# A change to a kernel

A Trainium2 kernel in Tile. Each change is traced through the code before it is run; then its result is given, and at the end why.

## The inputs

From the reference program:

~~~python
D_MODEL = 1024
BATCH = 1
SEQ = 256
DEPTH = 1
GRID_W = 64
CTX_LEN = 256
MIX_WIDTH = D_MODEL // 2
HEAD_DIM = 64
GQA_HEADS = MIX_WIDTH // HEAD_DIM
GQA_KV_HEADS = GQA_HEADS // 4
NA_HEADS = MIX_WIDTH // HEAD_DIM
NA_WIN_ROWS = 8
NA_WIN_COLS = 16
FOURIER_WIDTH = MIX_WIDTH
FOURIER_GROUPS = 4
FOURIER_GROUP_DIM = FOURIER_WIDTH // FOURIER_GROUPS
CONV_WIDTH = MIX_WIDTH
CONV_KERNEL = 31
N_BRANCHES = 4
N_EXPERTS = 16
N_EXPERT_GROUPS = 4
EXPERTS_PER_GROUP = N_EXPERTS // N_EXPERT_GROUPS
TOP_K = 2
EXPERT_FF = D_MODEL // 2
Q_BLOCK = 128
ROPE_THETA = 10000.0
EPS = 1e-6
ATTN_SCALE = HEAD_DIM ** -0.5
GQA_Q_WIDTH = GQA_HEADS * HEAD_DIM
GQA_KV_WIDTH = GQA_KV_HEADS * HEAD_DIM
NA_WIDTH = NA_HEADS * HEAD_DIM
PROJ_SIZES = (GQA_Q_WIDTH, GQA_KV_WIDTH, GQA_KV_WIDTH, NA_WIDTH, NA_WIDTH, NA_WIDTH,
              FOURIER_WIDTH, 2 * CONV_WIDTH, N_BRANCHES * D_MODEL)
PROJ_SPLITS = tuple(int(v) for v in np.cumsum(PROJ_SIZES)[:-1])
def setup_inputs(seed: int = 0) -> dict:
    key = jax.random.key(seed)
    ks = jax.random.split(key, 22)
    D = D_MODEL
    def nrm(k, shape, std):
        return jax.random.normal(k, shape, jnp.float32) * std
    return {
        "x": nrm(ks[0], (BATCH, SEQ, D), 1.0),
        "c": nrm(ks[1], (BATCH, D), 1.0),
        "ctx": nrm(ks[2], (BATCH, CTX_LEN, D), 1.0),
        "c_ctx": nrm(ks[3], (D,), 1.0),
        "w_mod": nrm(ks[4], (DEPTH, D, 6 * D), 0.5 * D ** -0.5),
        "b_mod": nrm(ks[5], (DEPTH, 6 * D), 0.02),
        "norm1_g": 1.0 + nrm(ks[6], (DEPTH, D), 0.02),
        "norm2_g": 1.0 + nrm(ks[7], (DEPTH, D), 0.02),
        "w_in": nrm(ks[8], (DEPTH, D, IN_WIDTH), D ** -0.5),
        "q_norm_g": 1.0 + nrm(ks[9], (DEPTH, HEAD_DIM), 0.02),
        "k_norm_g": 1.0 + nrm(ks[10], (DEPTH, HEAD_DIM), 0.02),
        "na_rpb": nrm(ks[11], (DEPTH, NA_HEADS, 2 * NA_WIN_ROWS - 1, 2 * NA_WIN_COLS - 1), 0.02),
        "conv_w": nrm(ks[12], (DEPTH, CONV_KERNEL, CONV_WIDTH), CONV_KERNEL ** -0.5),
        "conv_b": nrm(ks[13], (DEPTH, CONV_WIDTH), 0.01),
        "conv_norm_g": 1.0 + nrm(ks[14], (DEPTH, CONV_WIDTH), 0.02),
        "w_branch": nrm(ks[15], (DEPTH, N_BRANCHES, MIX_WIDTH, D), MIX_WIDTH ** -0.5),
        "w_out": nrm(ks[16], (DEPTH, D, D), D ** -0.5),
        "w_router": nrm(ks[17], (D, N_EXPERTS), D ** -0.5),
        "router_bias": nrm(ks[18], (N_EXPERTS,), 0.01),
        "w_expert_gu": nrm(ks[19], (DEPTH, N_EXPERTS, D, 2 * EXPERT_FF), D ** -0.5),
        "w_expert_down": nrm(ks[20], (DEPTH, N_EXPERTS, EXPERT_FF, D), EXPERT_FF ** -0.5),
        "final_norm_g": 1.0 + nrm(ks[21], (D,), 0.02),
    }
def setup_inputs(seed=0):
    import zlib
    import numpy as np
    out = dict(_drawn_inputs(seed))
    spreads = {}
    factors = {'norm1_g': 5.516,
     'q_norm_g': 5.938,
     'k_norm_g': 8.0,
     'na_rpb': 64.0,
     'conv_b': 28.343,
     'conv_norm_g': 38.879,
     'final_norm_g': 7.511,
     'norm2_g': 7.797,
     'router_bias': 3.606}
    for name, (base, spread) in spreads.items():
        noise = np.random.default_rng([zlib.crc32(name.encode()), seed]).standard_normal(out[name].shape)
        drawn = base * np.exp(spread * noise) if base else spread * noise
        out[name] = __import__('jax').numpy.asarray(drawn.astype(out[name].dtype))
    for name, factor in factors.items():
        out[name] = (out[name] * factor).astype(out[name].dtype)
    return out
~~~

## The kernel

This version passes the check below. Parts that the changes do not touch are left out, as marked.

~~~python
from contextlib import ExitStack
import numpy as np
import concourse.bass as bass
import concourse.tile as tile
from concourse import mybir
from concourse._compat import with_exitstack
F32 = mybir.dt.float32
F32R = mybir.dt.float32r
I32 = mybir.dt.int32
BF16 = mybir.dt.bfloat16
AF = mybir.ActivationFunctionType
ALU = mybir.AluOpType
AX = mybir.AxisListType
ET = mybir.EngineType
PSUM = bass.MemoryType.PSUM
P = 128
D = 1024
S = 256
NK = D // P
NT = S // P
# ... lines 21 to 25 left out
NE = 16
FF = 512
CAP = 64
# ... lines 29 to 35 left out
for _n, _w in (
    ("cc", 16), ("n1g", 8), ("n2g", 8), ("ident", 128), ("iota", CAP), ("mhalf", 2), ("slot", 4), ("rep", 128), ("blk4", 4),
    ("pow2", 48), ("bm", 48),
    ("convw", 4 * KC), ("convb", 4), ("convg", 4), ("ones", 128), ("tri", 128), ("ropec", 128), ("ropes", 128), ("qg", 64),
    ("qgs", 64), ("kg", 64), ("kgs", 64), ("wr", 128), ("rb8", 32), ("low4", 128),
):
# ... lines 42 to 47 stand in the diff
    V, SC, G, PE = nc.vector, nc.scalar, nc.gpsimd, nc.tensor
    def dump(name, ap):
        if dbg is not None and name in dbg:
            nc.gpsimd.dma_start(dbg[name], ap)
    N_W, N_H = 4, 9
    cp = ctx.enter_context(tc.tile_pool(name="cp", bufs=1))
    small = ctx.enter_context(tc.tile_pool(name="small", bufs=4))
# ... lines 55 to 62 left out
    def mm_t(name):
        return pt("mm", name)
    def sc_t(name):
        return pt("sc", name)
    def tr_t(name):
        return pt("tr", name)
# ... lines 69 to 75 left out
    ident = pks("ident")
    mhalf = pks("mhalf")
    ones = pks("ones")
    xs = cp.tile([P, NT, D], F32, name="xs")
# ... lines 80 to 86 left out
    def rstd_of(dst, ssum, n, cols):
        G.tensor_scalar(dst, ssum, 1.0 / n, EPS, op0=ALU.mult, op1=ALU.add)
        G.tensor_tensor(dst, dst, mhalf[:, 0:1].to_broadcast([P, cols]) if cols > 2 else mhalf[:, :cols], op=ALU.pow)
    rp = ctx.enter_context(tc.tile_pool(name="rp", bufs=1))
# ... lines 91 to 105 left out
    def t4(name, shape, dt=F32):
# ... lines 107 to 109 left out
    def t2(name, shape=(P, 512), dt=F32, tag="t2", bufs=7):
# ... lines 111 to 118 left out
    SC.activation(cth, cc, AF.Tanh, scale=0.5)
    csil = mp.tile([P, NK, 32], F32, name="csil")
    V.memset(csil, 0.0)
    V.scalar_tensor_tensor(cth, cth, 1.0, cc, op0=ALU.add, op1=ALU.mult)
    V.tensor_scalar_mul(csil[:, :, 0:2], cth, 0.5)
    bm = pks("bm").rearrange("p (s j b) -> p s j b", s=3, j=4)
    def mod_set(s, out):
# ... lines 126 to 134 left out
        for h in range(2):
            (V.tensor_copy if h else SC.copy)(m[:, 256 * h : 256 * h + 256], acc[:, 256 * h : 256 * h + 256])
        t = tr_t(f"mt_{s}")
        for b in range(4):
            PE.transpose(t[:, 128 * b : 128 * (b + 1)], m[:, 128 * b : 128 * (b + 1)], ident)
        mt = small.tile([P, 4, 4, 2], F32, name=f"mc_{s}", tag="mc", bufs=2)
        V.tensor_tensor(mt.rearrange("p j b r -> p b j r"), t.rearrange("p (b j r) -> p b j r", b=4, j=4)[:, :, :, 0:2],
                        bm[:, s].rearrange("p j b -> p b j").unsqueeze(3).to_broadcast([P, 4, 4, 2]), op=ALU.add)
        out.append(mt)
    def mod_sums(i, res):
        acc = mp.tile([P, D], F32, name=f"acc{i}", tag="macc", bufs=1)
        for k2 in range(NK // 2):
            wm = wp.tile([P, 2, D], F32, tag="w", name=f"wv{i}_{k2}")
            nc.sync.dma_start(wm, A["w_mod"][2 * P * k2 : 2 * P * (k2 + 1), D * i : D * (i + 1)]
                              .rearrange("(k p) n -> p k n", p=P))
            for k in (2 * k2, 2 * k2 + 1):
                for j in range(2):
                    s = slice(512 * j, 512 * j + 512)
                    if k == 0:
                        V.tensor_scalar_mul(acc[:, s], wm[:, k % 2, s], csil[:, k, 0:1])
                    else:
                        V.scalar_tensor_tensor(acc[:, s], wm[:, k % 2, s], csil[:, k, 0:1], acc[:, s],
                                               op0=ALU.mult, op1=ALU.add)
                yield
        res.append(acc)
    def mod_cols(i, dst):
        res = []
# ... lines 162 to 168 stand in the diff
        ssum = small.tile([P, NT], F32, name=f"ss{name}", tag="ss")
        for t in range(NT):
            SC.activation(xT[:, 1024 * t : 1024 * (t + 1)], src[:, t, :], AF.Square, accum_out=ssum[:, t : t + 1])
        rstd = small.tile([P, NT], F32, name=f"rs{name}", tag="rs")
        rstd_of(rstd, ssum, D, NT)
        for t in range(NT):
            V.tensor_scalar_mul(dst[:, t, :], src[:, t, :], rstd[:, t : t + 1])
        for kk in range(4):
            tp = tr_t(f"xtr{name}{kk}")
            for k2 in range(2):
                for t in range(NT):
                    PE.transpose(tp[:, 256 * k2 + 128 * t : 256 * k2 + 128 * (t + 1)],
                                 dst[:, t, (2 * kk + k2) * P : (2 * kk + k2 + 1) * P], ident)
            (SC.copy if kk % 2 else V.tensor_copy)(xT[:, 512 * kk : 512 * (kk + 1)], tp)
        return xT.rearrange("p (k t) -> p k t", k=NK)
    H = []
    def modulated(xT, r, name):
        hi = big(f"hhi{name}", F32R).rearrange("p (k t) -> p k t", k=NK)
        lo = big(f"hlo{name}", F32R).rearrange("p (k t) -> p k t", k=NK)
        for k in range(NK):
            f = xT[:, k, :]
            if k % 2 == 0:
                V.tensor_scalar(f, f, a1[:, k, r : r + 1], sh1[:, k, r : r + 1], op0=ALU.mult, op1=ALU.add)
            else:
                SC.activation(f, f, AF.Identity, scale=a1[:, k, r : r + 1], bias=sh1[:, k, r : r + 1])
# ... lines 194 to 215 left out
    def stream(src, kt, name, sub=V.tensor_tensor):
# ... lines 217 to 227 left out
    def product(src, kt, targets, name, ws=None):
# ... lines 229 to 243 left out
    def in_cols(c0, name, kind, rs=(0,), ws=None):
# ... lines 245 to 261 left out
    def rest_of_mod():
        yield from mod_cols(4, a2)
        V.scalar_tensor_tensor(a2, a2, 1.0, pks("n2g"), op0=ALU.add, op1=ALU.mult)
        yield from mod_cols(3, sh2)
        wr = pks("wr").rearrange("p (k e) -> p k e", k=NK)
        V.tensor_tensor(wr2, wr, a2.unsqueeze(2).to_broadcast([P, NK, NE]), op=ALU.mult)
# ... lines 268 to 272 left out
        res = []
# ... lines 274 to 293 left out
        V.tensor_tensor(dst, src, tmp, op=ALU.add)
# ... lines 295 to 297 left out
        V.tensor_reduce(dst, sq, axis=AX.X, op=ALU.add)
        rstd_of(dst, dst, HD, nh)
    def split(hi, lo, src, scale=None):
        if scale is None:
            SC.copy(hi, src)
            V.tensor_sub(lo, src, hi.bitcast(F32))
        else:
            SC.activation(hi, src, AF.Copy, scale=scale)
            V.scalar_tensor_tensor(lo, src, scale, hi.bitcast(F32), op0=ALU.mult, op1=ALU.subtract)
    def stacked(dst, lower, upper, eng):
        for h in range(2):
            own, other = slice(64 * h, 64 * h + 64), slice(64 - 64 * h, 128 - 64 * h)
            eng[0](dst(h)[own], lower[own])
            eng[1](dst(h)[other], upper[own])
    qG = big("qG", F32R).rearrange("p (g i q) -> p g i q", g=2, i=4)
# ... lines 313 to 317 left out
    for t in range(NT):
        qq = t2(f"qq{t}", (P, NH, HD))
        for c in range(2):
            SC.copy(qq[:, 4 * c : 4 * c + 4, :], gq[c][:, 256 * t : 256 * t + 256].rearrange("p (h d) -> p h d", h=4))
        head_rstd(qs[:, t, :], qq, NH, f"q{t}")
        G.tensor_scalar_mul(qs[:, t, :], qs[:, t, :], HD ** -0.5)
# ... lines 324 to 326 left out
        tp = tr_t(f"qtr{t}")
        for i in range(4):
            PE.transpose(tp[:, 128 * i : 128 * (i + 1)], qr[:, i].rearrange("p g d -> p (g d)"), ident)
        qhl = [t2(f"q{v}{t}", (P, 4, P), F32R, "st", 2) for v in "hl"]
        split(*qhl, tp.rearrange("p (i q) -> p i q", i=4))
# ... lines 332 to 338 stand in the diff
        for t in range(NT):
            kt = 2 * r + t
            acc = gkv[r][:, 256 * t : 256 * t + 256]
            SC.copy(vg[:, kt, :], acc[:, 128:256])
            kk = bp.tile([P, 2, HD], F32, name=f"kk{kt}", tag="kk", bufs=2)
            SC.copy(kk, acc[:, :128].rearrange("p (h d) -> p h d", h=2))
            kr = small.tile([P, 2], F32, name=f"kr{kt}", tag="kr")
            head_rstd(kr, kk, 2, f"k{kt}")
            kn = bp.tile([P, 2, HD], F32, name=f"kn{kt}", tag="kn", bufs=2)
            for h in range(2):
                V.tensor_scalar_mul(kk[:, h, :], kk[:, h, :], kr[:, h : h + 1])
            if r == 0:
                rope(kn, kk, "k", t, 2)
            else:
                V.tensor_tensor(kn, kk, pks("kg").unsqueeze(1).to_broadcast([P, 2, HD]), op=ALU.mult)
# ... lines 354 to 360 stand in the diff
    G.memset(zp[:, :, 0 : KC // 2], 0.0)
    G.memset(zp[:, :, KC // 2 + S :], 0.0)
    tb = t4("tb", (P, CT, S))
    for c in range(2):
        acc, = in_cols(3328 + 256 * c, f"cb{c}", ch_major)
        SC.activation(tb[:, 2 * c : 2 * c + 2, :], halves(acc), AF.Tanh, scale=0.5)
    cv = t4("cv", (P, CT, S))
    convw = pks("convw").rearrange("p (c k) -> p c k", c=CT)
    for c in range(2):
        acc, = in_cols(2816 + 256 * c, f"ca{c}", ch_major)
        V.scalar_tensor_tensor(zp[:, 2 * c : 2 * c + 2, KC // 2 : KC // 2 + S], tb[:, 2 * c : 2 * c + 2, :], 1.0,
                               halves(acc), op0=ALU.add, op1=ALU.mult)
    def conv_taps():
        for ct in range(CT):
            V.tensor_scalar_mul(cv[:, ct, :], zp[:, ct, 0:S], convw[:, ct, 0:1])
            for j in range(1, KC):
                V.scalar_tensor_tensor(cv[:, ct, :], zp[:, ct, j : j + S], convw[:, ct, j : j + 1], cv[:, ct, :],
                                       op0=ALU.mult, op1=ALU.add)
                yield
            V.tensor_scalar(cv[:, ct, :], cv[:, ct, :], 0.5, pks("convb")[:, ct : ct + 1], op0=ALU.mult, op1=ALU.add)
    taps = conv_taps()
    aside.append((1, 0, 4, taps))
    def attention(name, q_of, k_of, v_of, scale_of, bias, y):
        yhi, ylo = y
        for m in range(NH // 2):
# ... lines 386 to 416 left out
            for t in range(NT):
                for kt in range(4):
                    for hh in range(2):
                        PE.matmul(o[64 * hh : 64 * hh + 64, 128 * t : 128 * t + 128], v_of(2 * m + hh, kt),
                                  PTs[hh][t][:, 128 * kt : 128 * kt + 128], start=(kt == 0), stop=(kt == 3))
            split(yhi[:, m, :], ylo[:, m, :], o[:, :S])
# ... lines 423 to 426 left out
    for c in range(2):
        accs = in_cols(1280 + 256 * c, f"nk{c}", ch_major, (0, 1))
        for r in range(2):
            m, s = slice(2 * c, 2 * c + 2), slice(256 * r, 256 * r + 256)
            khl = [t2(f"nk{v}{c}{r}", (P, 2, S), F32R, "st", 2) for v in "hl"]
            split(*khl, halves(accs[r]))
            stacked(lambda h: kTn[h][:, m, s], *khl, (SC.copy, SC.copy))
    vn = big("vn").rearrange("p (k c) -> p k c", k=4)
    for c in range(2):
        accs = in_cols(1792 + 256 * c, f"nv{c}", tok_major, (0, 1))
        for r in range(2):
            SC.copy(vn[:, 2 * r : 2 * r + 2, 256 * c : 256 * c + 256], halves(accs[r]))
    def half(h, i):
# ... lines 440 to 447 stand in the diff
    qN = big("qN", F32R).rearrange("p (h m q) -> p h m q", h=2, m=4)
    qNl = t4("qNl", (P, 4, S), F32R)
    for c in range(2):
        acc, = in_cols(768 + 256 * c, f"nq{c}", ch_major)
        m = slice(2 * c, 2 * c + 2)
        qh = t2(f"nqh{c}", (P, 2, S), F32R, "st", 2)
        split(qh, qNl[:, m, :], halves(acc), HD ** -0.5)
        stacked(lambda h: qN[:, h, m, :], qh, qh, (SC.copy, SC.copy))
    uf = t4("uf", (P, NT, MIX))
    for c in range(2):
        acc, = in_cols(2304 + 256 * c, f"fu{c}", tok_major)
        SC.copy(uf[:, :, 256 * c : 256 * c + 256], halves(acc))
    y1 = new_y(1)
    attention("n",
              lambda h, t, i: (qNl[half(h % 2, 1)] if i else qN[:, h % 2])[:, h // 2, 128 * t : 128 * t + 128],
              lambda h, i: kTn[h % 2][half(h % 2, i), h // 2, :],
              lambda h, kt: vn[:, kt, 64 * h : 64 * h + 64],
# ... lines 465 to 490 left out
    def conv_post():
# ... lines 492 to 498 left out
        for t in range(NT):
            for ct in range(CT):
                PE.matmul(ss[:, 2 * t : 2 * t + 2], sq[:, 256 * ct + 128 * t : 256 * ct + 128 * t + 128],
                          ones[:, 0:2], start=(ct == 0), stop=(ct == CT - 1))
        rs = small.tile([P, NT], F32, name="crs", tag="rs")
        V.tensor_copy(rs, ss[:, 0:4].rearrange("p (t r) -> p t r", r=2)[:, :, 0])
        rstd_of(rs, rs, MIX, NT)
        bc = tr_t("cbc")
        for t in range(NT):
            PE.matmul(bc[:, 128 * t : 128 * t + 128], rs[:, t : t + 1].to_broadcast([P, P]), ident,
                      start=True, stop=True)
        hg = small.tile([P, CT], F32, name="chg", tag="chg", bufs=1)
        G.tensor_scalar_mul(hg, pks("convg"), 0.5)
        V.tensor_tensor(cv, cv, bc[:, :S].unsqueeze(1).to_broadcast([P, CT, S]), op=ALU.mult)
        for ct in range(CT):
            SC.activation(th[:, ct, :], cv[:, ct, :], AF.Tanh, scale=hg[:, ct : ct + 1])
            V.scalar_tensor_tensor(cv[:, ct, :], th[:, ct, :], 1.0, cv[:, ct, :], op0=ALU.add, op1=ALU.mult)
            split(y[0][:, ct, :], y[1][:, ct, :], cv[:, ct, :], hg[:, ct : ct + 1])
        dump("y3", y[0].bitcast(F32))
        return y
    units = "hhhh22222hhhwwww"
    pools = dict(h=(hp, "h"), w=(wp, "w"))
    n_units = [0]
    W = {}
# ... lines 523 to 529 stand in the diff
            pair, r = divmod(n_units[0], 12)
            pool, tag = pools[units[n_units[0] % len(units)]]
            n_units[0] += 1
            e, q = 2 * pair + r % 2, r // 2
# ... lines 534 to 538 left out
    for n, get in ((0, lambda: y0), (1, lambda: y1), (2, fourier), (3, conv_post)):
        if n == 2:
            g1row = big("g1row")
            nc.gpsimd.dma_start(g1row[:, :D], A["b_mod"][2 * D : 3 * D].unsqueeze(0).to_broadcast([P, D]))
# ... lines 543 to 547 left out
        for half in range(2):
            gts = []
            for c in range(2):
                acc, = in_cols(3840 + 1024 * n + 512 * half + 256 * c, f"gl{n}{half}{c}", ch_major)
                gt = gp.tile([P, 512], F32, name=f"gt{n}{half}{c}", tag="gt")
                SC.activation(gt, acc, AF.Tanh, scale=0.5)
# ... lines 554 to 558 left out
            for c in range(2):
                k0 = 4 * half + 2 * c
# ... lines 561 to 563 left out
                else:
                    V.scalar_tensor_tensor(gts[c], gts[c], 1.0, zs[c], op0=ALU.add, op1=ALU.mult)
                    G.tensor_tensor(mt, mt, gts[c], op=ALU.add)
# ... lines 567 to 572 left out
    for k in range(NK):
        split(mh[:, k, :], ml[:, k, :], merged[:, k, :], 0.5)
    for j in range(2):
        t = tr_t(f"g1r{j}")
        PE.matmul(t, ones, g1acc[0][:, 512 * j : 512 * (j + 1)], start=True, stop=True)
        V.tensor_tensor(g1row[:, 512 * j : 512 * (j + 1)], g1row[:, 512 * j : 512 * (j + 1)], t, op=ALU.add)
    lg = [pt("md", "logits0"), sc_t("logits1")]
    ssp = small.tile([P, NT, 4], F32, name="ssp", tag="ssp", bufs=1)
    for c in range(4):
# ... lines 582 to 584 left out
        cs = slice(256 * c, 256 * c + 256)
        for t in range(NT):
            xc = xs[:, t, cs]
            tmp = gp.tile([P, 512], F32, name=f"xo{c}{t}", tag="gt")
            V.tensor_tensor(tmp[:, :256], accs[t][:, :256], g1row[:, cs], op=ALU.mult)
# ... lines 590 to 596 stand in the diff
                kk = 2 * c + k
                PE.matmul(lg[t][:, :NE], tmp[:, 256 + 128 * k : 256 + 128 * (k + 1)], wr2[:, kk, :],
                          start=(kk == 0), stop=(kk == NK - 1))
    dump("x2", xs)
# ... lines 601 to 603 left out
    V.tensor_reduce(rstd, ssp, axis=AX.X, op=ALU.add)
    rstd_of(rstd, rstd, D, NT)
    scr = rp.tile([P, NT, NE], F32, name="scr")
    for t in range(NT):
        V.scalar_tensor_tensor(scr[:, t, :], lg[t][:, :NE], rstd[:, t : t + 1], crow, op0=ALU.mult, op1=ALU.add)
    last_exp = SC.activation(scr, scr, AF.Exp, scale=-1.0)
    V.tensor_scalar(scr, scr, 1.0, None, op0=ALU.add)
# ... lines 611 to 614 left out
    V.tensor_tensor(sel2, scr.rearrange("p t (g i) -> p (t g) i", g=NG).unsqueeze(2).to_broadcast([P, N8, 2, 4]),
                    pks("rb8").rearrange("p (n i) -> p n i", i=4).unsqueeze(2).to_broadcast([P, N8, 2, 4]), op=ALU.add)
# ... lines 617 to 620 left out
    def scr_t(*shape):
# ... lines 622 to 631 left out
        V.tensor_tensor(gt, vj, vi, op=ALU.is_gt)
        V.tensor_tensor(eq, vj, vi, op=ALU.is_equal)
        gf, ef = (v.rearrange("p n i j -> p (n i j)") for v in (gt, eq))
        V.tensor_tensor(ef, ef, low4[:, : 16 * n], op=ALU.mult)
        V.tensor_tensor(gf, gf, ef, op=ALU.add)
        rk = rp.tile([P, n, 4], F32, name=f"rk_{name}")
        V.tensor_reduce(rk, gt, axis=AX.X, op=ALU.add)
        return rk
    two = scr_t(N8, 2, 4)
    flat = sel2.rearrange("p n r i -> p n (r i)")
    for d in range(2):
        V.tensor_tensor(two[:, :, d, :], sel, flat[:, :, d + 1 : d + 5], op=ALU.add)
    gsum = rp.tile([P, N8], F32, name="gsum")
    V.tensor_reduce(gsum, two.rearrange("p n d i -> p n (d i)"), axis=AX.X, op=ALU.max)
# ... lines 646 to 650 left out
    last_route = V.scalar_tensor_tensor(mask, rk, 1.5, gsel.unsqueeze(2).to_broadcast([P, N8, 4]),
                                        op0=ALU.is_lt, op1=ALU.mult)
    maskv = mask.rearrange("p (t g) i -> p t (g i)", t=NT)
    cum = tr_t("cum")
    for t in range(NT):
        for t2_ in range(t + 1):
            PE.matmul(cum[:, NE * t : NE * t + NE], tri16 if t2_ == t else ones16, maskv[:, t2_, :],
                      start=(t2_ == 0), stop=(t2_ == t))
    for t in range(NT):
        PE.matmul(cum[:, NE * NT : NE * NT + NE], ones16, maskv[:, t, :], start=(t == 0), stop=(t == NT - 1))
    key = rp.tile([P, NT, NE], F32, name="key")
    V.tensor_tensor(key, cum[:, : NT * NE].rearrange("p (t e) -> p t e", t=NT), maskv, op=ALU.mult)
    key16 = rp.tile([P, NT, NE], BF16, name="key16")
    G.tensor_copy(key16, key)
    cntf = rp.tile([P, NE], F32, name="cntf")
    V.tensor_copy(cntf, cum[:, NT * NE : NT * NE + NE])
# ... lines 667 to 681 stand in the diff
    set_banks(ctx, "psB", gu=2, y=2, sc=2, tr=2)
    iota = pks("iota")
    def mm(*a, **k):
        tc.keep_in_program_order(PE.matmul(*a, **k))
    def tr(*a):
        tc.keep_in_program_order(PE.transpose(*a))
    ep = ctx.enter_context(tc.tile_pool(name="ep", bufs=2, reuse_waits="tile"))
    zero16 = rp.tile([P, 2], BF16, name="zero16")
    G.memset(zero16, 0.0)
    rep4 = rp.tile([P, P], F32R, name="rep4")
    G.tensor_copy(rep4, pks("rep"))
    last_oh = []
    def onehot(name, cols, first, tag, bufs):
        res = []
        for t in range(NT):
            kv = cols(t)
            ne = kv.shape[-1]
            oh = ep.tile([P, 4 if tag == "oh" else 1, CAP], F32R, name=f"oh{name}{t}", tag=f"{tag}{t}", bufs=bufs)[:, :ne, :]
            if first == 0:
                last_oh[:] = [V.tensor_tensor(oh, iota.unsqueeze(1).to_broadcast([P, ne, CAP]),
                                              kv.unsqueeze(2).to_broadcast([P, ne, CAP]), op=ALU.is_equal)]
            else:
                for c in range(ne):
                    V.scalar_tensor_tensor(oh[:, c, :], iota, float(first + CAP * c), kv[:, c : c + 1].to_broadcast([P, CAP]),
                                           op0=ALU.add, op1=ALU.is_equal)
            res.append(oh.rearrange("p e s -> p (e s)"))
        return res
    def modulated2(dst, src, k):
        if k % 2:
            SC.activation(dst, src, AF.Identity, scale=a2[:, k : k + 1], bias=sh2[:, k : k + 1])
        else:
            V.tensor_scalar(dst, src, a2[:, k : k + 1], sh2[:, k : k + 1], op0=ALU.mult, op1=ALU.add)
    def gather_step(hg, oh, k, name):
        n = oh[0].shape[-1]
        g = (sc_t if k % 2 else tr_t)(f"ga{name}{k}")[:, :n]
# ... lines 717 to 723 stand in the diff
        for k in ks:
            for e, (gu, slots) in enumerate(members):
                wv = gu[k].rearrange("p (a j n) -> p a j n", a=2, j=2)
                for p in range(2):
                    r = 64 * p + 32 * e
                    mm(acc[r : r + 32, :].rearrange("p (a n) -> p a n", a=2), slots(k), wv[:, :, p, :],
                       start=(k == 0), stop=(k == NK - 1))
            beside(k)
    def hidden(si, acc):
        n = si.shape[-1]
        SC.activation(si, acc[:, :n], AF.Silu)
# ... lines 735 to 741 stand in the diff
                for p in range(2):
                    r = 64 * (f // 2) + 32 * e
                    d = 64 * p + 32 * e
                    h = p ^ flip
                    mm(y[d : d + 32, :], hT[:, f % 2, r : r + 32], dn[f][:, 512 * h : 512 * h + 512], start=(f == 0), stop=(f == 3))
    def gated(ys, y, gsl, flip, yh, yl):
        V.scalar_tensor_tensor(ys, y, gsl, G2[flip], op0=ALU.mult, op1=ALU.mult)
        for p in range(2):
            r = slice(64 * p, 64 * p + 64)
            split(yh[r, p ^ flip, :], yl[r, p ^ flip, :], ys[r, :])
    def scatter(name, t, j, parts):
        o = sc_t(f"sc{name}{t}{j}")
        for i, (a, b) in enumerate(parts):
            mm(o, a[:, 128 * t : 128 * t + 128], b, start=(i == 0), stop=(i == len(parts) - 1))
        ao = xs[:, t, 512 * j : 512 * j + 512]
        V.tensor_tensor(ao, ao, o, op=ALU.add)
    def places(name, lhs):
        tp = tr_t(f"ot{name}")[:, :S]
        for t in range(NT):
            mm(tp[:, 128 * t : 128 * t + 128], lhs(t), ident16, start=True, stop=True)
        return tp
    def compared(tp, c, name, tag="oTv", bufs=1):
        ohT = ep.tile([P, S], F32R, name=f"oT{name}", tag=tag, bufs=bufs)
        V.tensor_scalar(ohT, tp, pks("slot")[:, c : c + 1], None, op0=ALU.is_equal)
# ... lines 766 to 778 left out
        tp = tr_t(f"gs{pair}")
# ... lines 780 to 791 left out
    def key_rows(pair):
        kr = ep.tile([P, NT, 2, 2, SB], BF16, name=f"kr{pair}", tag="kr", bufs=1)
        for t in range(NT):
            G.tensor_copy(kr[:, t], key16[:, t, 2 * pair : 2 * pair + 2].unsqueeze(1).unsqueeze(3).to_broadcast([P, 2, 2, SB]))
        return kr
    def more_gather(e):
        oh = onehot(f"v{e}", lambda t: key[:, t, e : e + 1], CAP, "ohv", 1)
        rows = ep.tile([P, 2, 512], F32, name=f"rw{e}", tag="ys", bufs=1)
        for h in range(2):
            g = sc_t(f"gav{e}{h}")
            i = 0
            for t in range(NT):
                for src in (xh, xl):
                    mm(g[:CAP, :], oh[t], src[:, t, 512 * h : 512 * h + 512], start=(i == 0), stop=(i == 2 * NT - 1))
                    i += 1
            (V.tensor_copy if h else SC.copy)(rows[:CAP, h, :], g[:CAP, :])
        tp = tr_t(f"gsv{e}")
        for p in range(2):
            for t in range(NT):
                mm(tp[64 * p : 64 * p + 64, 0:2], oh[t].bitcast(F32), gate[:, t, e : e + 1].to_broadcast([P, 2]),
                   start=(t == 0), stop=(t == NT - 1))
        gsl = ep.tile([P, 1], F32, name=f"gslv{e}", tag="gslv", bufs=4)
        V.tensor_copy(gsl, tp[:, 0:1])
        hg = ep.tile([P, NK, CAP], F32, name=f"hgv{e}", tag="hgv", bufs=2)
# ... lines 816 to 822 stand in the diff
    def more_up(e, hg):
        acc = pt("y", f"guv{e}")
        for k in range(NK):
            wv = W[e][0][k].rearrange("p (a j n) -> p a j n", a=2, j=2)
            for p in range(2):
                mm(acc[64 * p : 64 * p + 64, :].rearrange("p (a n) -> p a n", a=2), hg[:, k, :], wv[:, :, p, :],
                   start=(k == 0), stop=(k == NK - 1))
        si = ep.tile([P, 256], F32, name=f"siv{e}", tag="siv", bufs=2)
        hidden(si, acc)
        return si
    def more_down(e, gsl, si):
        tp = tr_t(f"htv{e}")
        turn_hidden(tp, si)
        hT = ep.tile([P, 2, 128], F32, name=f"hTv{e}", tag="hTv", bufs=1)
        V.tensor_copy(hT.rearrange("p c s -> p (c s)"), tp[:, :256])
        ohT = compared(places(f"v{e}", lambda t: key16[:, t, e : e + 1].to_broadcast([P, P])), 2, f"v{e}")
        y = pt("gu", f"yv{e}")
        for f in range(4):
            r = 64 * (f // 2)
            for p in range(2):
                mm(y[64 * p : 64 * p + 64, :], hT[:, f % 2, r : r + 64], W[e][1][f][:, 512 * p : 512 * p + 512],
                   start=(f == 0), stop=(f == 3))
        ys = ep.tile([P, 2, 512], F32, name=f"ysv{e}", tag="ys", bufs=1)[:, 0, :]
        Y = [ep.tile([P, 512], F32R, name=f"y{n}v{e}", tag=f"y{n}v", bufs=1) for n in "hl"]
        for c in range(2):
            s = slice(256 * c, 256 * c + 256)
            V.scalar_tensor_tensor(ys[:, s], y[:, s], gsl, G2[0][:, s], op0=ALU.mult, op1=ALU.mult)
            split(Y[0][:, s], Y[1][:, s], ys[:, s])
        for t in range(NT):
            for j in range(2):
                r = slice(64 * j, 64 * j + 64)
                scatter(f"v{e}", t, j, [(ohT[r], v[r]) for v in Y])
    def rest(e):
# ... lines 856 to 858 left out
        oh = []
        for t in range(NT):
            o = ep.tile([P, 4 * CAP], F32R, name=f"ohr{e}{t}", tag=f"oh{t}", bufs=1)[:, :P]
            for c in range(2):
                V.scalar_tensor_tensor(o[:, CAP * c : CAP * c + CAP], iota, float(2 * CAP + CAP * c),
                                       key[:, t, e : e + 1].to_broadcast([P, CAP]), op0=ALU.add, op1=ALU.is_equal)
            oh.append(o)
        hg = ep.tile([P, NK, P], F32, name=f"hgr{e}", tag="hg", bufs=2)
        for k in range(NK):
            gather_step(lambda k: hg[:, k, :], oh, k, f"r{e}")
        tp = tr_t(f"gsr{e}")
        for t in range(NT):
            mm(tp[:, 0:2], oh[t].bitcast(F32), gate[:, t, e : e + 1].to_broadcast([P, 2]), start=(t == 0), stop=(t == NT - 1))
        gsl = ep.tile([P, 1], F32, name=f"gslr{e}", tag="gslv", bufs=4)
        V.tensor_copy(gsl, tp[:, 0:1])
        acc = [pt("gu", f"gur{e}{a}") for a in range(2)]
        for k in range(NK):
            for a in range(2):
                mm(acc[a], hg[:, k, :], gu[k][:, 512 * a : 512 * a + 512], start=(k == 0), stop=(k == NK - 1))
        si = ep.tile([P, 512], F32, name=f"sir{e}", tag="si", bufs=1)
        SC.activation(si, acc[0], AF.Silu)
# ... lines 880 to 886 stand in the diff
        ys = [pt("y", f"yr{e}{h}") for h in range(2)]
        for f in range(4):
            for h in range(2):
                mm(ys[h], hT[:, 128 * f : 128 * f + 128], dn[f][:, 512 * h : 512 * h + 512], start=(f == 0), stop=(f == 3))
        for h in range(2):
            s = ep.tile([P, 2, 512], F32, name=f"ysr{e}{h}", tag="ys", bufs=1)[:, 0, :]
            for p in range(2):
                r = slice(64 * p, 64 * p + 64)
                V.scalar_tensor_tensor(s[r], ys[h][r], gsl[r], G2[p ^ h][r], op0=ALU.mult, op1=ALU.mult)
            Y = [ep.tile([P, 512], F32R, name=f"y{n}r{e}{h}", tag=f"y{n}v", bufs=1) for n in "hl"]
            split(*Y, s)
            for t in range(NT):
                scatter(f"r{e}{h}", t, h, [(ohT, v) for v in Y])
    def hint(label, cond):
        for eng in (ET.PE, ET.DVE, ET.Activation):
            traced = nc.cur_bb.bb.instructions
            n, before = len(traced), next(x for x in reversed(traced) if x.engine == eng)
            tc.mark_branch_hint_location(label, cond, engines=[eng])
            for x in nc.cur_bb.bb.instructions[n:]:
                tc.add_manual_dep(x, before.name, mybir.DependencyInfo(mybir.DependencyClass.NoSync, mybir.DependencyReason.DATA),
                                  reason="hint")
    new_group(0)
    after_oh = last_oh[0]
    n_first = 2
# ... lines 911 to 917 stand in the diff
    engs = [ET.PE, ET.DVE, ET.Activation]
    load_units(24 - n_units[0])
    top = 2 ** 16 - 1
    def flags_and_gates():
# ... lines 922 to 924 left out
        V.tensor_scalar(fl[:, 8:16], fl[:, 0:8], float(CAP), None, op0=ALU.is_gt)
        V.tensor_scalar(fl[:, 0:8], fl[:, 0:8], float(SB), None, op0=ALU.is_gt)
        V.tensor_scalar(fl[:, 16:32], cntf, float(CAP), None, op0=ALU.is_gt)
        V.tensor_scalar(fl[:, 32:48], cntf, float(2 * CAP), None, op0=ALU.is_gt)
        V.tensor_tensor(fl, fl, pks("pow2"), op=ALU.mult)
        fsum = rp.tile([P, 3], F32, name="fsum")
        V.tensor_reduce(fsum, fl.rearrange("p (w b) -> p w b", w=3), axis=AX.X, op=ALU.add)
        flags = rp.tile([P, 3], I32, name="flags")
        V.tensor_copy(flags, fsum)
        gate = rp.tile([P, NT, NE], F32, name="gate")
        V.tensor_tensor(gate, maskv, scr, op=ALU.mult)
        gs = rp.tile([P, NT], F32, name="gs")
        V.tensor_reduce(gs, gate, axis=AX.X, op=ALU.add)
        V.reciprocal(gs, gs)
        V.tensor_tensor(gate, gate, gs.unsqueeze(2).to_broadcast([P, NT, NE]), op=ALU.mult)
        dump("gate", gate)
        gate2 = rp.tile([P, NT, NE, 2], F32R, name="gate2")
        split(gate2[:, :, :, 0], gate2[:, :, :, 1], gate)
# ... lines 943 to 953 stand in the diff
                scatter(f"e{pair}", t, j, [(ohTs[pair][j], v[:, j, :]) for v in Ys[pair]])
    bits = {}
    def first_steps(k):
        nonlocal_flags(k)
# ... lines 958 to 961 left out
    def nonlocal_flags(k):
        if k == 4:
            bits["fg"] = flags_and_gates()
        if k == 6:
            f = bits["fg"][0]
            bits["fpe"] = nc.values_load(f[0:1, 0:1], engines=[ET.PE], min_val=0, max_val=top)
            bits["fpair"] = nc.values_load(f[0:1, 0:1], engines=engs, min_val=0, max_val=top)
            bits["fmore"] = nc.values_load(f[0:1, 1:2], engines=engs, min_val=0, max_val=top)
    for pair in range(NPAIR):
        if 0 < pair < NPAIR - 1:
            load_units(12)
        blocks = [pt("gu", f"gu{pair}{b}") for b in range(2)]
        mm(blocks[1], zero16[:, 0:1].to_broadcast([P, P]), zero16[:, 0:1].to_broadcast([P, 512]), start=True, stop=True)
        beside = first_steps if pair == 0 else (lambda k: None)
        up_steps(blocks[0], members(pair, 0), range(NK), beside)
# ... lines 977 to 992 stand in the diff
        gate_rows(pair, *gp_)
        tp = tr_t(f"ht{pair}")
        for b in range(2):
            turn_hidden(tp[:, 256 * b : 256 * b + 256], si[:, b, :])
        hT = ep.tile([P, 2, 2, 128], F32, name=f"hT{pair}", tag="hT", bufs=1)
        SC.copy(hT.rearrange("p b c s -> p (b c s)"), tp)
        kr = key_rows(pair)
        tp = places(f"e{pair}", lambda t: kr[:, t].rearrange("p q e s -> p (q e s)"))
        ohTs[pair] = [compared(tp, c, f"e{pair}{c}", "oT", 2) for c in range(2)]
        if pair % 2 and pair + 1 < NPAIR:
# ... lines 1003 to 1010 stand in the diff
        ys_ = [pt("y", f"y{pair}{b}") for b in range(2)]
        mm(ys_[1], zero16[:, 0:1].to_broadcast([P, P]), zero16[:, 0:1].to_broadcast([P, 512]), start=True, stop=True)
        dns = [W[2 * pair + e][1] for e in range(2)]
# ... lines 1014 to 1043 stand in the diff
    col = (t % GRID_W).astype(np.float32)
    n = HD // 4
    inv = (np.float32(10000.0) ** (-np.arange(n, dtype=np.float32) / np.float32(n))).astype(np.float32)
    ang = np.concatenate([row[:, None] * inv, col[:, None] * inv], axis=-1).astype(np.float32)
    c, s = np.cos(ang), np.sin(ang)
    cc = np.repeat(c, 2, axis=1)
    ss = np.stack([-s, s], axis=-1).reshape(S, HD)
    return cc.astype(np.float32), ss.astype(np.float32)
def _dft_tables():
# ... lines 1053 to 1057 left out
    sn[:, HS - 1] = 0.0
    cl = np.concatenate([np.cos(a)[:, :HS], sn], axis=1) / np.sqrt(S)
    cl = cl.reshape(NT, P, 2 * HS).transpose(1, 0, 2).reshape(P, -1)
    cd = np.concatenate([np.cos(b), -np.sin(b)], axis=1) / np.sqrt(P)
# ... lines 1062 to 1067 stand in the diff
    swap = lambda v: v.reshape(-1, 2)[:, ::-1].reshape(-1)
    cc, ss = _rope_tables()
    tab = lambda v: v.reshape(NT, P, HD).transpose(1, 0, 2).reshape(P, -1)
# ... lines 1071 to 1085 stand in the diff
        & (np.arange(P)[:, None] // CAP == np.arange(P)[None, :] // SB % 2),
        blk4=np.arange(P)[:, None] // SB == np.arange(4)[None, :], pow2=rows(2.0 ** np.concatenate([np.arange(16), np.arange(16), np.arange(16)])),
    )
    pk = np.empty((P, PKW), np.float32)
# ... lines 1090 to 1100 left out
    return dict(
        pk=pk, b_mod=f["b_mod"][0], x=f["x"][0], ctx=f["ctx"][0], w_mod=f["w_mod"][0], w_in=f["w_in"][0],
        dft=_dft_tables(), bias=bias, w_branch=f["w_branch"][0], w_out=f["w_out"][0],
        w_gu=f["w_expert_gu"][0], w_down=f["w_expert_down"][0], fng=f["final_norm_g"],
# ... lines 1105 to 1119 left out
~~~

## The check

Each version is built for the chip and then run in the instruction-level simulator with its race detector on. The run must end, and the outputs must be finite and agree with the reference within bounds. A version can fail by a data race, a semaphore race, a deadlock, NaN or inf, wrong values, a read of memory that it has not written, or a refusal by the build. The simulator fills memory that was never written with NaN and refuses most reads of bytes that still belong to an earlier tile. Tile gives a tile its slot at its first write; tiles of one tag take their slots in the order in which the code first writes them, while other ready work may be reordered; a deadlock over slots is found when the kernel is built.

## Change 1, to the kernel above

~~~diff
--- before.py
+++ after.py
@@ -42,6 +42,8 @@
     _PK[_n] = (_off, _w)
     _off += _w
 PKW = _off
+def chan(k):
+    return slice(2 * P * (k // 2) + k % 2, 2 * P * (k // 2 + 1), 2)
 @with_exitstack
 def mixer_moe(ctx: ExitStack, tc: tile.TileContext, A, out, dbg=None):
     nc = tc.nc
@@ -162,7 +164,7 @@
         yield from mod_sums(i, res)
         t = pt("md", f"mt_{i}")
         for b in range(NK):
-            PE.matmul(t[:, 2 * b : 2 * b + 2], res[0][:, P * b : P * (b + 1)], ones[:, 0:2], start=True, stop=True)
+            PE.matmul(t[:, 2 * b : 2 * b + 2], res[0][:, chan(b)], ones[:, 0:2], start=True, stop=True)
         V.tensor_tensor(dst, t[:, : 2 * NK].rearrange("p (b r) -> p b r", r=2)[:, :, 0],
                         pks("bm")[:, NK * i : NK * (i + 1)], op=ALU.add)
     def turned_norm(src, dst, xT, name):
@@ -332,7 +334,10 @@
         stacked(lambda g: qG[:, g, :, 128 * t : 128 * (t + 1)], *qhl, (SC.copy, SC.copy))
     kG = big("kG", F32R)
     kT = kG[:, :1024].rearrange("p (g k n) -> p g k n", g=2, k=4)
-    kTl = kG[:, 1024:1536].rearrange("p (k n) -> p k n", k=4)
+    kTl = kG[:, 1024:2048].rearrange("p (g k n) -> p g k n", g=2, k=4)
+    for g in range(2):
+        hs = slice(64 - 64 * g, 128 - 64 * g)
+        SC.activation(kTl[hs, g], ident[hs].unsqueeze(1).to_broadcast([64, 4, P]), AF.Copy, scale=0.0)
     vg = bp.tile([P, 4, P], F32, name="vg")
     gkv = in_cols(512, "gkv", tok_major, (0, 1))
     for r in range(2):
@@ -354,7 +359,10 @@
             tp = tr_t(f"ktr{kt}")
             PE.transpose(tp[:, :P], kn.rearrange("p h d -> p (h d)"), ident)
             kh = bp.tile([P, P], F32R, name=f"kh{kt}", tag="kh", bufs=2)
-            split(kh, kTl[:, kt, :], tp[:, :P])
+            SC.copy(kh, tp[:, :P])
+            for g in range(2):
+                hs = slice(64 * g, 64 * g + 64)
+                V.tensor_sub(kTl[hs, g, kt], tp[hs, :P], kh[hs].bitcast(F32))
             stacked(lambda g: kT[:, g, kt, :], kh, kh, (SC.copy, SC.copy))
     CT = 4
     zp = t4("zp", (P, CT, S + KC - 1))
@@ -440,8 +448,8 @@
         return slice(64 * h, 64 * h + 64) if i else slice(0, P)
     y0 = new_y(0)
     attention("g",
-              lambda h, t, i: qG[half(h // 4, i), h // 4, h % 4, 128 * t : 128 * t + 128],
-              lambda h, i: (kTl[half(h // 4, 1)] if i else kT[:, h // 4]).rearrange("p k n -> p (k n)"),
+              lambda h, t, i: qG[:, h // 4, h % 4, 128 * t : 128 * t + 128],
+              lambda h, i: (kTl if i else kT)[:, h // 4].rearrange("p k n -> p (k n)"),
               lambda h, kt: vg[:, kt, 64 * (h // 4) : 64 * (h // 4) + 64],
               lambda h, t: qs[:, t, h : h + 1], None, y0)
     dump("y0", y0[0].bitcast(F32))
@@ -523,7 +531,7 @@
     def load_unit(e, q, pool, tag):
         t = pool.tile([P, 2, 1024], F32, name=f"we{e}_{q}", tag=tag)
         src = A["w_gu"][e, 256 * q : 256 * (q + 1), :] if q < 4 else A["w_down"][e, 256 * (q - 4) : 256 * (q - 3), :]
-        nc.sync.dma_start(t, src.rearrange("(k p) n -> p k n", p=P))
+        nc.sync.dma_start(t, src.rearrange("(p k) n -> p k n", k=2))
         return [t[:, 0, :], t[:, 1, :]]
     def load_units(n):
         for _ in range(n):
@@ -590,7 +598,7 @@
             V.tensor_tensor(xc, xc, tmp[:, :256], op=ALU.add)
             tp = tr_t(f"x2tr{c}{t}")
             for k in range(2):
-                PE.transpose(tp[:, 128 * k : 128 * (k + 1)], xs[:, t, P * (2 * c + k) : P * (2 * c + k + 1)], ident)
+                PE.transpose(tp[:, 128 * k : 128 * (k + 1)], xs[:, t, chan(2 * c + k)], ident)
             SC.copy(tmp[:, 256:], tp[:, :256])
             SC.activation(tmp[:, :256], xc, AF.Square, accum_out=ssp[:, t, c : c + 1])
             for k in range(2):
@@ -667,15 +675,15 @@
     with tc.issue_after(last_exp.ins if hasattr(last_exp, "ins") else last_exp):
         for t in range(NT):
             last_xh = SC.activation(xh[:, t, :], xs[:, t, :], AF.Copy, scale=rstd[:, t : t + 1])
-    def low_rows(k0, k1):
-        s = slice(P * k0, P * k1)
+    def low_rows(k):
+        s = chan(k)
         for t in range(NT):
             V.scalar_tensor_tensor(xl[:, t, s], xs[:, t, s], rstd[:, t : t + 1], xh[:, t, s].bitcast(F32),
                                    op0=ALU.mult, op1=ALU.subtract)
     with tc.issue_after(last_xh.ins if hasattr(last_xh, "ins") else last_xh):
         SC.activation(rp.tile([P, 1], F32, name="warm"), mhalf[:, 0:1], AF.Silu)
     with tc.issue_after(last_route.ins if hasattr(last_route, "ins") else last_route):
-        low_rows(0, 1)
+        low_rows(0)
     dump("key", key)
     load_units(max(0, N_W2 + 6 - n_units[0]))
     phase_a.close()
@@ -717,7 +725,7 @@
         i = 0
         for t in range(NT):
             for src in (xh, xl):
-                mm(g, src[:, t, P * k : P * (k + 1)], oh[t], start=(i == 0), stop=(i == 2 * NT - 1))
+                mm(g, src[:, t, chan(k)], oh[t], start=(i == 0), stop=(i == 2 * NT - 1))
                 i += 1
         modulated2(hg(k), g, k)
     def up_steps(acc, members, ks, beside=lambda k: None):
@@ -735,7 +743,7 @@
         V.tensor_tensor(si, si, acc[:, n:], op=ALU.mult)
     def turn_hidden(tp, si):
         for c in range(2):
-            tr(tp[:, 128 * c : 128 * c + 128], si[:, 128 * c : 128 * c + 128], ident)
+            tr(tp[:, 128 * c : 128 * c + 128], si[:, c::2], ident)
     def down(y, hT, dns, flip):
         for f in range(4):
             for e, dn in enumerate(dns):
@@ -816,7 +824,7 @@
         tp = tr_t(f"gtv{e}")
         for k in range(NK):
             d = tp[:, CAP * k : CAP * (k + 1)]
-            tr(d, rows[:CAP, k // 4, P * (k % 4) : P * (k % 4 + 1)], ident[:CAP, :CAP])
+            tr(d, rows.rearrange("p h n -> p (h n)")[:CAP, chan(k)], ident[:CAP, :CAP])
         for k in range(NK):
             modulated2(hg[:, k, :], tp[:, CAP * k : CAP * (k + 1)], k)
         return hg, gsl
@@ -880,7 +888,7 @@
         V.tensor_tensor(si, si, acc[1], op=ALU.mult)
         tp = tr_t(f"htr{e}")
         for f in range(4):
-            tr(tp[:, 128 * f : 128 * f + 128], si[:, 128 * f : 128 * f + 128], ident)
+            tr(tp[:, 128 * f : 128 * f + 128], si[:, chan(f)], ident)
         hT = ep.tile([P, 512], F32, name=f"hTr{e}", tag="hT", bufs=1)
         V.tensor_copy(hT, tp)
         ohT = compared(places(f"r{e}", lambda t: key16[:, t, e : e + 1].to_broadcast([P, P])), 3, f"r{e}")
@@ -911,7 +919,7 @@
     def first_gather(k):
         if k:
             with tc.issue_after(after_oh.ins if hasattr(after_oh, "ins") else after_oh):
-                low_rows(k, k + 1)
+                low_rows(k)
         group_step(0, k)
     for k in range(n_first):
         first_gather(k)
@@ -943,11 +951,31 @@
         return flags, gate, gate2
     NPAIR = NE // 2
     rows_of, si_of = {}, {}
-    def more_of(pair, f):
+    def if_more(bit, f):
+        with tc.If((fmore & (1 << bit)) > 0):
+            f(bit)
+    def of(pair):
+        return (2 * pair, 2 * pair + 1)
+    def rows_for(e):
+        rows_of[e] = more_gather(e)
+    def up_for(e):
+        si_of[e] = more_up(e, rows_of[e][0])
+    def more_first():
+        with tc.If((fpair & (1 << 8)) > 0):
+            for e in of(0):
+                if_more(e, lambda e: (rows_for(e), up_for(e)))
+    def more_ups(pair):
         with tc.If((fpair & (1 << (8 + pair))) > 0):
-            for e in (2 * pair, 2 * pair + 1):
-                with tc.If((fmore & (1 << e)) > 0):
-                    f(e)
+            for e in of(pair):
+                if_more(e, up_for)
+    def more_rest(pair):
+        two = pair + 1 < NPAIR
+        with tc.If((fpair & ((3 if two else 1) << (8 + pair))) > 0):
+            for e in of(pair):
+                if_more(e, lambda e: more_down(e, rows_of[e][1], si_of[e]))
+            if two:
+                for e in of(pair + 1):
+                    if_more(e, rows_for)
     def scatter_pair(pair):
         for t in range(NT):
             for j in range(2):
@@ -977,16 +1005,16 @@
         flags, gate, gate2 = bits["fg"]
         fpe, fpair, fmore = (bits[n] for n in ("fpe", "fpair", "fmore"))
         if pair == NPAIR - 2:
-            frest = nc.values_load(flags[0:1, 2:3], engines=engs + [ET.SP], min_val=0, max_val=top)
+            others = [ET.DVE, ET.Activation, ET.Pool, ET.SP]
+            frest = nc.values_load(flags[0:1, 2:3], engines=[ET.PE] + others, min_val=0, max_val=top)
+            fnone = nc.values_load(flags[0:1, 2:3], engines=others, min_val=0, max_val=top)
         both = (fpe & (1 << pair)) > 0
         with tc.If(both):
             up_steps(blocks[1], members(pair, 1), range(NK))
         si = ep.tile([P, 2, 256], F32, name=f"si{pair}", tag="si", bufs=1)
         for b in range(2):
             hidden(si[:, b, :], blocks[b])
-        if pair == 0:
-            more_of(0, lambda e: rows_of.__setitem__(e, more_gather(e)))
-        more_of(pair, lambda e: si_of.__setitem__(e, more_up(e, rows_of[e][0])))
+        more_ups(pair) if pair else more_first()
         gp_ = gate_pair(pair)
         if pair:
             scatter_pair(pair - 1)
@@ -1003,8 +1031,6 @@
             new_group(pair // 2 + 1)
             for k in range(NK):
                 group_step(pair // 2 + 1, k)
-        if pair + 1 < NPAIR:
-            more_of(pair + 1, lambda e: rows_of.__setitem__(e, more_gather(e)))
         if pair == NPAIR - 2:
             fng = pk[:, _PK["convw"][0] : _PK["convw"][0] + D]
             nc.sync.dma_start(fng, A["fng"].unsqueeze(0).to_broadcast([P, D]))
@@ -1014,30 +1040,34 @@
         down(ys_[0], hT[:, 0], dns, 0)
         with tc.If(both):
             down(ys_[1], hT[:, 1], dns, 1)
-        more_of(pair, lambda e: more_down(e, rows_of[e][1], si_of[e]))
+        more_rest(pair)
         Ys[pair] = [ep.tile([P, 2, 512], F32R, name=f"y{n}{pair}", tag=f"y{n}", bufs=1) for n in "hl"]
         ys = ep.tile([P, 2, 512], F32, name=f"ys{pair}", tag="ys", bufs=1)
         for b in range(2):
             gated(ys[:, b, :], ys_[b], gates_[pair][:, b : b + 1], b, *Ys[pair])
     hint("rest", frest > 0)
     scatter_pair(NPAIR - 1)
+    junk = ep.tile([P, 2, 512], F32, name="junk", tag="ys", bufs=1)
+    fss = small.tile([P, NT, 4], F32, name="fss", tag="fss", bufs=1)
+    def final_norm():
+        for t in range(NT):
+            for h in range(2):
+                SC.activation(junk[:, h, :], xs[:, t, 512 * h : 512 * h + 512], AF.Square,
+                              accum_out=fss[:, t, h : h + 1])
+            fr = fss[:, t, 2:3]
+            G.tensor_tensor(fr, fss[:, t, 0:1], fss[:, t, 1:2], op=ALU.add)
+            rstd_of(fr, fr, D, 1)
+            for h in range(2):
+                s = slice(512 * h, 512 * h + 512)
+                V.scalar_tensor_tensor(xs[:, t, s], xs[:, t, s], fr, fng[:, s], op0=ALU.mult, op1=ALU.mult)
+                (nc.sync if h else nc.scalar).dma_start(out[128 * t : 128 * t + 128, s], xs[:, t, s])
+    with tc.If(fnone < 1):
+        final_norm()
     with tc.If(frest > 0, label="rest"):
         for e in range(NE):
             with tc.If((frest & (1 << e)) > 0):
                 rest(e)
-    junk = ep.tile([P, 2, 512], F32, name="junk", tag="ys", bufs=1)
-    fss = small.tile([P, NT, 2], F32, name="fss", tag="fss", bufs=1)
-    for t in range(NT):
-        for h in range(2):
-            SC.activation(junk[:, h, :], xs[:, t, 512 * h : 512 * h + 512], AF.Square,
-                          accum_out=fss[:, t, h : h + 1])
-        fr = small.tile([P, 2], F32, name=f"fr{t}", tag="rs")
-        G.tensor_tensor(fr[:, 0:1], fss[:, t, 0:1], fss[:, t, 1:2], op=ALU.add)
-        rstd_of(fr[:, 0:1], fr[:, 0:1], D, 1)
-        for h in range(2):
-            s = slice(512 * h, 512 * h + 512)
-            V.scalar_tensor_tensor(xs[:, t, s], xs[:, t, s], fr[:, 0:1], fng[:, s], op0=ALU.mult, op1=ALU.mult)
-            (nc.sync if h else nc.scalar).dma_start(out[128 * t : 128 * t + 128, s], xs[:, t, s])
+        final_norm()
 def _rope_tables():
     t = np.arange(S)
     row = (t // GRID_W).astype(np.float32)
@@ -1062,6 +1092,9 @@
     return np.concatenate([cl, cd], axis=1).astype(np.float32)
 def _cols(v):
     return np.asarray(v).reshape(-1, P).T
+def _pairs(v):
+    v = np.asarray(v).reshape(-1, P, 2, *np.asarray(v).shape[1:])
+    return np.moveaxis(v, 1, 0).reshape(P, -1)
 def layout(i):
     f = {k: np.asarray(v) for k, v in i.items()}
     rows = lambda v: np.broadcast_to(np.asarray(v)[None, :], (P, v.shape[0]))
@@ -1071,15 +1104,15 @@
     qg, kg = f["q_norm_g"][0], f["k_norm_g"][0]
     parts = dict(
         cc=np.stack([_cols(f["c"][0]), _cols(f["c_ctx"])], axis=2).reshape(P, -1),
-        n1g=_cols(f["norm1_g"][0]), n2g=_cols(f["norm2_g"][0]),
+        n1g=_cols(f["norm1_g"][0]), n2g=_pairs(f["norm2_g"][0]),
         ident=np.eye(P), convw=f["conv_w"][0].T.reshape(4, P, KC).transpose(1, 0, 2).reshape(P, -1),
         convb=_cols(f["conv_b"][0]), convg=_cols(f["conv_norm_g"][0]),
         ones=np.ones((P, P)), tri=np.triu(np.ones((P, P))),
         iota=rows(np.arange(1, CAP + 1)), ropec=tab(cc), ropes=tab(ss),
         qg=rows(qg), qgs=rows(swap(qg)), kg=rows(kg), kgs=rows(swap(kg)),
-        wr=f["w_router"].reshape(NK, P, NE).transpose(1, 0, 2).reshape(P, -1), rb8=rows(np.tile(f["router_bias"], NT)),
+        wr=_pairs(f["w_router"]), rb8=rows(np.tile(f["router_bias"], NT)),
         low4=rows(np.tile(np.tril(np.ones((4, 4)), -1).reshape(-1), 8)), mhalf=np.full((P, 2), -0.5),
-        bm=_cols(f["b_mod"][0]),
+        bm=np.concatenate([(_pairs if s in (3, 4) else _cols)(f["b_mod"][0][D * s : D * (s + 1)]) for s in range(6)], axis=1),
         slot=np.stack([32 * (np.arange(P) // 64) + np.arange(P) % 32 + 1, 32 * (1 - np.arange(P) // 64) + np.arange(P) % 32 + 1,
                        np.arange(P) % CAP + CAP + 1, np.arange(P) + 2 * CAP + 1], axis=1),
         rep=(np.arange(P)[:, None] % SB == np.arange(P)[None, :] % SB)
~~~

### Trace

1. The hunks in order.
   - `chan(k)`: a strided slice of 128 channels.
   - `mod_cols`: the stationary operand becomes `res[0][:, chan(b)]`.
   - `kTl`: grows to `kG[:, 1024:2048]`, with a zero fill on ScalarE, split subtracts and full-height operands in `attention("g")`.
   - `load_unit`: rows `(p k)` instead of `(k p)`.
   - `x2tr` transposes, `low_rows`, `gather_step`, `turn_hidden`, `gtv` and `htr`: strided slices.
   - The `more_*` conditionals are regrouped; the gather for the next pair moves behind `more_down`.
   - `frest` gains Pool and `fnone` is new.
   - `junk` (tag `ys`, `bufs=1`) and `fss` (now `[P, NT, 4]`) are created before the `rest` block; `final_norm` is traced twice.
   - `_pairs` lays out `n2g`, `wr` and sections 3 and 4 of `bm`.

2. Does `chan` stay in bounds and cover each channel once? k=0 gives slice(0,256,2), or 0,2,...,254. k=3 gives slice(257,512,2), or 257,...,511. k=7 gives slice(769,1024,2), or 769,...,1023. Each has 128 elements, so the eight slices partition 1024.

3. Do the tables agree with it? `_pairs` reshapes 1024 values to [4,128,2] and moves the 128 first, so column 2j+r at partition p is channel 256j+2p+r. `chan(2j+r)` at position p is the same channel. `w_router` becomes [128,4,2,16], flattened to 128 columns, its declared width. `a2` and `sh2` come from `mod_cols(4, a2)` and `mod_cols(3, sh2)`, the two sections given `_pairs`. The router product pairs `xs[:, t, chan(2 * c + k)]` with `wr2[:, kk, :]`, kk=2c+k, whose channels lie inside the columns `cs` just updated. These agree.

4. Do the expert weights agree? Unit q, partition p, plane k holds row 256q+2p+k, so `gu[2q+k]` is `chan(2q+k)`, as in `gather_step` and `gtv`. For the hidden dimension, row half p of the accumulator holds features 256p to 256p+255; `si[:, c::2]` puts 256p+2i+c at partition i. `down` takes f=2p+c, and `dn[f]` has row 256p+2i+c. In `rest`, `chan(f)` for f=0..3 on 512 columns gives the same set. The contractions pair correctly.

5. Does `low_rows(k)` fill what `gather_step` reads? Both use `chan(k)`; `first_gather(k)` calls it before `group_step(0, k)`, and k=0 is written earlier. `xh` is written over the whole row. A dependency tracker that merges interleaved ranges would add waits in program order only, which form no cycle. No unwritten read arises.

6. Is the new `kTl` fully written? The tile spans 2·4·128 = 1024 columns from 1024, ending at 2048, the width that `big` supports for the `(k t)` view with NK=8 and 256 tokens. For g=0 the zero fill covers partitions 64–127, and the subtracts cover 0–63 for kt=0..3; g=1 is the mirror. The source of the zeros is `ident`, finite and written by its load. In the second product the other half holds q's low part against zeros, adding zero. Each subtract has one PSUM and one SBUF input starting on the same quadrant; the Trainium skill's VectorE access rule permits one PSUM tensor input. The values stay right. The allocator for `big` is left out.

7. Do the regrouped conditionals miss a producer? `more_first` gathers and runs up for experts 0 and 1. `more_rest(0)` tests `3 << 8`, so it enters for pair 0 or pair 1; the inner `fmore` bits select the expert. It gathers experts 2 and 3 before `more_ups(1)`. At pair 7 the mask is `1 << 15`, within `top`. `gslv` has four slots: two for the current pair, two for the next. `hgv` has two, and the current pair's tiles are finished in `more_ups` before the next gather. In `more_rest` the `y` PSUM pair is held by `ys_`, while `more_down` uses `gu`, `tr` and `sc`. The `ys` rows are read out by the `gtv` transposes before the pair's own `ys` is written. These tags turn over.

8. Are the engines of the final blocks covered? `final_norm` uses ScalarE, Pool, VectorE and SP, all in `others`; `rest` adds PE, which `frest` holds. `fnone < 1` and `frest > 0` are complementary readings of one flag word.

9. How long does `junk` hold its slot? It is created once: `junk = ep.tile([P, 2, 512], F32, name="junk", tag="ys", bufs=1)`. Its first write is the Square activation in the `final_norm()` under `tc.If(fnone < 1)`. Its last accessor is the same activation in the second `final_norm()`, at the end of the `rest` block. A tile is released after all its accessors, in whichever conditional block they stand.

10. What needs that slot in between? For each expert, `rest(e)` creates `s = ep.tile([P, 2, 512], F32, name=f"ysr{e}{h}", tag="ys", bufs=1)` in the same pool. Its first write, the `V.scalar_tensor_tensor(s[r], ...)`, is traced after the first write of `junk` and before the second `final_norm()`. With one slot, `ysr00` needs the release of `junk`, which needs the second `final_norm`.

11. Can the second use move ahead? It reads and rewrites `xs`, which `scatter` inside `rest` updates through `V.tensor_tensor(ao, ao, o, op=ALU.add)`, so it must follow the scatters, and these need the split of `ysr`. The chain closes: `ysr00` → release of `junk` → second `final_norm` → scatter into `xs` → `ysr00`. Mutual exclusion at run time does not help, because slots are assigned at build over both traced bodies. In the old code `junk` was first written after the `rest` block, so this lifetime did not exist.

12. Does `fss` share the problem? Tag `fss` has one tile, with column 2 receiving the sum before `rstd_of` reads it. No fault there.

13. Weighing: the layout changes agree on every index traced, and the attention change is complete. The one-slot cycle on `ys` is independent of data and schedule and is met while building, before any numerics. The forecast is a slot deadlock found by the build.

Verdict before the run: it deadlocks (chance of passing: 6 in 100).

### Result

The version deadlocked.

~~~text
DeadlockException: Deadlock detected!
Tile ysr00_8786 (needed by I-8660, BassTileConditionalBlock from kernel.py::1068) is waiting for a slot of tag 'ys' of pool 'ep' (bufs=1); all of that tag's slots are held by junk_8638.
If the tiles on a line above must be live at the same time, raise bufs= for their tag or give some of them another tag.
  line 1149, in kernel: with tile.TileContext(nc) as tc:
~~~

## Trying a fix

Steps 9 to 11 found it: `junk_8638` holds the one slot of tag 'ys' (pool 'ep', bufs=1) that `ysr00_8786` awaits. Each traced body needs its own `junk`. Raising bufs would cost space; `fss` has no rival for its tag.

~~~diff
--- before.py
+++ after.py
@@ -1048,7 +1048,7 @@
     hint("rest", frest > 0)
     scatter_pair(NPAIR - 1)
-    junk = ep.tile([P, 2, 512], F32, name="junk", tag="ys", bufs=1)
     fss = small.tile([P, NT, 4], F32, name="fss", tag="fss", bufs=1)
-    def final_norm():
+    def final_norm(v):
+        junk = ep.tile([P, 2, 512], F32, name=f"junk{v}", tag="ys", bufs=1)
         for t in range(NT):
             for h in range(2):
@@ -1063,10 +1063,10 @@
                 (nc.sync if h else nc.scalar).dma_start(out[128 * t : 128 * t + 128, s], xs[:, t, s])
     with tc.If(fnone < 1):
-        final_norm()
+        final_norm(0)
     with tc.If(frest > 0, label="rest"):
         for e in range(NE):
             with tc.If((frest & (1 << e)) > 0):
                 rest(e)
-        final_norm()
+        final_norm(1)
 def _rope_tables():
     t = np.arange(S)
~~~

`junk0` ends with the `fnone < 1` block, so `ysr00` can follow it, and `junk1` follows the last `ysr` tile. The slots then turn over in traced order with no added space. The risk is a fault that the deadlock hid: the two exclusive blocks on different engine sets, the shared `fss`, or numerics never run. The message names only this tag, which favours a pass. Chance of passing: 80 in 100.

The patched version passed the check.

The pass confirms that a tile for each traced body ends the slot deadlock and that nothing behind it fails the check; the patched version was not run on a chip. It does not show that every conditional body ran. The patch cures the fault and gives up no part of the change: `bufs=1` stays, and `fss` stays shared, since no other printed tile has its tag.

## Why change 1 failed

A slot is freed only after the last traced access of its tile. That branches exclude each other at run time plays no part, because slots are assigned over both bodies. The run fits this rule: the message shows the one slot still held by `junk` when `ysr00` needs it, and the patch, which only gives each body its own tile, passes. Before the change, `final_norm` did not exist and `junk` was first written after the `rest` block, when the `ysr` tiles were finished.

On a chip. The build stops while the instructions are being ordered, so no program exists and nothing reaches a chip.

The trace in hindsight. The forecast was right. Steps 9 and 10 decided it: one `junk` tile spans both calls, and `ysr00` falls between them on a one-slot tag.

The message names the waiter and the holder, but it does not print what keeps the second `final_norm()` behind the waiter; step 11 reads that link from the code. Step 6 rests on left-out lines for the width of `big`.

The patched version passes with the channel layout, `kTl` and the regrouped conditionals unchanged. They are therefore sound as far as this check's inputs reach; a conditional body that those inputs do not enter is built but its values are not tested.

To carry over. When a tile is used again later in the traced code, in the same conditional block or in another, count the slots of its tag from its first write to its last use. If code in between needs more slots than are left, and the last use must follow that code, the build finds a deadlock. A helper that is traced twice over a tile created outside it is one way to get there.
